# A change to a kernel

A Trainium2 kernel in raw Bass. Each change is traced through the code before it is run; then its result is given, and at the end why.

## The inputs

From the reference program:

~~~python
D_MODEL = 1024
BATCH = 1
SEQ = 256
DEPTH = 1
GRID_W = 64
CTX_LEN = 256
BLK = 128
WINDOW = 128
ROPE_BASE = 10000.0
EPS = 1e-6
NEG = -1e30
A_HEADS = 8
A_KV = 2
A_DH = 64
B_GROUPS = 4
B_DG = 64
B_CHUNK = 128
C_HEADS = 4
C_DQ = 32
C_DV = 64
D_MIX = A_HEADS * A_DH + B_GROUPS * B_DG + C_HEADS * C_DV
OFF_AQ = 0
OFF_AK = OFF_AQ + A_HEADS * A_DH
OFF_AV = OFF_AK + A_KV * A_DH
OFF_BU = OFF_AV + A_KV * A_DH
OFF_BV = OFF_BU + B_GROUPS * B_DG
OFF_CQ = OFF_BV + B_GROUPS * B_DG
OFF_CK = OFF_CQ + C_HEADS * 2 * C_DQ
OFF_CV = OFF_CK + C_HEADS * 2 * C_DQ
D_IN = OFF_CV + C_HEADS * C_DV
MOE_GROUPS = 4
MOE_PER_GROUP = 4
N_EXPERTS = MOE_GROUPS * MOE_PER_GROUP
MOE_TOPK = 2
D_EXPERT = 512
DEPTH_2 = 2
HEAD_DIM = 64
ROPE_DIM = HEAD_DIM // 4
ROPE_THETA = 500000.0
Q_BLOCK = 128
NEG_INF = -1e30
RMS_EPS = 1e-6
NSA_HEADS = 4
NSA_CMP_LEN = 32
NSA_CMP_STRIDE = 16
NSA_CMP_HIDDEN = 128
NSA_SEL_LEN = 64
NSA_SEL_TOPK = 16
NSA_WINDOW = 512
NSA_FORCE_SCORE = 1e4
FOX_HEADS = 6
def setup_inputs(seed=0):
    out = dict(first_inputs(seed))
    for name, value in second_inputs(seed + 1).items():
        if name != "x":
            out[name + "_2"] = value
    return out
def setup_inputs(seed=0):
    import zlib
    import numpy as np
    out = dict(_drawn_inputs(seed))
    spreads = {}
    factors = {'b_ada': 6.269,
     'g_mix': 8.0,
     'sink': 8.0,
     'bs_tok': 8.0,
     'g_tok': 8.0,
     'lam_q1': 64.0,
     'lam_k1': 8.0,
     'lam_q2': 8.0,
     'lam_k2': 8.0,
     'g_sub': 64.0,
     'g_ffn': 8.0,
     'b_rg': 8.0,
     'b_re': 27.483,
     'g_final': 106.017,
     'norm_g_2': 10.852,
     'nsa_cmp_pe_2': 64.0,
     'ada_b_2': 5.283,
     'nsa_cmp_w1_2': 3.788,
     'nsa_cmp_w2_2': 3.224,
     'fox_f_bias_2': 3.517}
    for name, (base, spread) in spreads.items():
        noise = np.random.default_rng([zlib.crc32(name.encode()), seed]).standard_normal(out[name].shape)
        drawn = base * np.exp(spread * noise) if base else spread * noise
        out[name] = jnp.asarray(drawn.astype(out[name].dtype))
    for name, factor in factors.items():
        out[name] = (out[name] * factor).astype(out[name].dtype)
    return out
~~~

## The kernel

This version passes the check below. Parts that the changes do not touch are left out, as marked.

~~~python
from contextlib import ExitStack
import numpy as np
import concourse.bass as bass
from concourse import mybir
F32 = mybir.dt.float32
F32R = mybir.dt.float32r
BF16 = mybir.dt.bfloat16
ACT = mybir.ActivationFunctionType
ALU = mybir.AluOpType
AX = mybir.AxisListType
P = 128
S = 256
# ... lines 13 to 34 left out
NSA_H, DIL_H, FOX_H, HD = 4, 6, 6, 64
# ... lines 36 to 41 left out
C_VC, C_VS, C_VW, C_FQ, C_FK, C_FV, C_DV, C_G, C_F = 1280, 1344, 1408, 1472, 1856, 2240, 2624, 3008, 3020
# ... lines 43 to 45 left out
T_DQ, T_DK, T_NQ, T_SW, T_WS, T_CV, T_FQ, T_FK = 0, 3, 6, 8, 9, 10, 11, 14
T_SCALED = {0, 1, 2, 6, 7, 11, 12, 13}
NTB = len(T_COLS)
# ... lines 49 to 63 left out
EARLY_HALVES = 16
SPLIT_HALVES = ()
QKV_HALVES = (26, 27)
FFN_HALVES = {(0, 0): (16, 10), (0, 1): (28, 10), (1, 0): (38, 10), (1, 1): (48, 0)}
GATE_AT = (4, 5)
assert FFN_HALVES[0, 1][0] >= B1_HALVES + 16 and FFN_HALVES[1, 1][0] == N_HALVES
def columns(fields):
    at, n = {}, 0
    for name, width in fields:
        at[name] = slice(n, n + width)
        n += width
    return at, n
S1, S1_W = columns([("c", 8), ("cc", 8), ("c2", 8), ("gmix", 8), ("gffn", 8), ("wr", 160), ("br", 20),
                    ("sink", 8), ("lam", 128), ("gtok", 256), ("gsub", 64), ("ws", 512), ("bs", 4),
                    ("bada", 48 + 72 * LAYERS)])
S2, S2_W = columns([("pe", 32), ("w2", 192), ("ng", 24), ("fb", 6)])
K1, K1_W = columns([("id", 128), ("ones", 128), ("tri", 128), ("cosA", 64), ("sinA", 64), ("cosC", 32), ("sinC", 32),
                    ("cos2", 16), ("sin2", 16), ("code", 20), ("iota", 128), ("g128", 4), ("b128", 5), ("gidx", 4), ("cmpm", 32), ("cmp01", 32), ("cmpno", 2), ("half", 2), ("eps", 2)])
class Signal:
    def __init__(self, sem, per=1, base=0):
        self.sem, self.per, self.base = sem, per, base
        self.up = (sem, 1)
    def at(self, k=0, layer=0):
        return self.sem, self.base + layer * self.per + (k + 1)
def bass_network(nc, W, AD, x_in, ctx_in, s1_in, s2_in, k1_in, masks_in, gf_in, out):
    with ExitStack() as ctx:
        def sb(name, shape, dt=F32):
            return ctx.enter_context(nc.sbuf_tensor(name, shape, dt))
        def sem(name):
            return ctx.enter_context(nc.semaphore(name))
        def sig(name, per=1):
            return Signal(sem(name), per)
        raw = sb("raw", [P, RING, UNIT])
        whi = sb("whi", [P, RING, UNIT], F32R)
        wlo = sb("wlo", [P, RING, UNIT], F32R)
        ada = sb("ada", [P, 2, UNIT])
        acc = sb("acc", [P, 2, 512])
        xs = sb("xs", [P, NT, D])
        xn = sb("xn", [P, NT, D])
        hhi = sb("hhi", [P, DC, S], F32R)
# ... lines 104 to 110 stand in the diff
        k1 = sb("k1", [P, K1_W])
        masks = sb("masks", [P, 4, 512], BF16)
        idb = sb("idb", [P, P], BF16)
        zb = sb("zb", [P, 512], BF16)
        mod1 = sb("mod1", [P, 4 * B1_HALVES])
        modc = sb("modc", [P, 16])
        mod2 = sb("mod2", [P, 4 * B2_HALVES])
        am = sb("am", [P, 8])
        am2 = sb("am2", [P, 8])
        gcol = sb("gcol", [P, 8])
        st = sb("st", [P, 16])
        rh = sb("rh", [P, 8, 20], F32R)
        rl = sb("rl", [P, 8, 20], F32R)
        sm = sb("sm", [P, 256])
        cs = sb("cs", [P, 24])
        z_at = nc.sbuf_base
        Z = sb("Z", [P, 10752])
        ZR = nc.alloc_sbuf_tensor_at("ZR", [P, 10752], F32R, offset=z_at)
        goi = sb("goi", [P, 1], mybir.dt.int32)
        PS = ctx.enter_context(nc.psum_tensor("PS", [P, 8, 512], F32))
        ident, ones, tri = k1[:, K1["id"]], k1[:, K1["ones"]], k1[:, K1["tri"]]
        def z(a, n):
            return Z[:, a:a + n]
        ntmp = z(0, 1024).rearrange("p (c n) -> p c n", c=8)
        first_tmp = z(0, 1024).rearrange("p (b n) -> p b n", b=2)
        diag = z(1024, 1024).rearrange("p (c n) -> p c n", c=8)
        gfin = z(2048, 1024)
        ytmp = z(8704, 2048).rearrange("p (t n) -> p t n", t=2)
        qf = z(3072, 2048).rearrange("p (t n) -> p t n", t=2)
        hs = z(3072, 512).rearrange("p (c n) -> p c n", c=2)
        hf = z(9216, 1024).rearrange("p (b c n) -> p b c n", b=2, c=2)
        hid_hi = zr[:, 0, :, :].rearrange("p (b c) n -> p b c n", b=4)
        hid_lo = zr[:, 1, :, :].rearrange("p (b c) n -> p b c n", b=4)
        pj = z(0, 4096).rearrange("p (t n) -> p t n", t=2)
        pc = z(4096, 1536).rearrange("p (t n) -> p t n", t=2)
        aq = z(5632, 1024).rearrange("p (b n) -> p b n", b=4)
        ak = [z(6656, 512).rearrange("p (s n) -> p s n", s=2), xn[:, :, 768:1024]]
        cq = z(7168, 512).rearrange("p (b n) -> p b n", b=2)
        ck = z(7680, 1024).rearrange("p (b n) -> p b n", b=2)
        pr = z(8704, 1024).rearrange("p (b n) -> p b n", b=2)
# ... lines 151 to 153 left out
        tb = z(6144, NTB * S).rearrange("p (b n) -> p b n", b=NTB)
# ... lines 155 to 204 left out
        def conv_hi(act, c, e=0):
# ... lines 206 to 215 left out
            nc.scalar.activation(whi[:, s], src, ACT.Copy).then_inc(hi_ready, 1)
# ... lines 217 to 306 left out
        def square_act(act, N, k, l, t, src, dst, x_at=None):
            if x_at:
                act.wait_ge(*x_at)
            nc.scalar.activation(dst[:, t], src[:, t], ACT.Square, scale=D ** -0.5,
                                 accum_out=st[:, t:t + 1]).then_inc(*N.ss.up)
        def scale_act(act, N, k, l, src, dst):
            act.wait_ge(*N.rstd.at(2 * k + 1, l))
            nc.scalar.activation(dst[:, 1], src[:, 1], ACT.Copy, scale=st[:, 5:6]).then_inc(*N.scaled[1].up)
# ... lines 315 to 337 left out
        def spread_act(act, N, k, l, t, hi, shift, banks, am_):
# ... lines 339 to 343 left out
            for c in range(4):
                nc.scalar.activation(ntmp[:, c], PS[:, banks[t][0], c * P:(c + 1) * P], ACT.Identity,
                                     scale=am_[:, c:c + 1], bias=shift[:, c:c + 1])
            act.drain()
            nc.scalar.activation(hi[:, 0:4, t * P:(t + 1) * P], ntmp[:, 0:4], ACT.Copy).then_inc(*N.hi.up)
            act.wait_ge(*N.fullB.at(n, l))
            nc.scalar.activation(hi[:, 4:8, t * P:(t + 1) * P], ntmp[:, 4:8], ACT.Copy).then_inc(*N.hi.up)
        def factors_dve(dve, N, scale, g, am_):
            nc.vector.scalar_tensor_tensor(am_[:, :], scale, 1.0, g, ALU.add, ALU.mult).then_inc(*N.am.up)
# ... lines 353 to 364 left out
        def split_act(act, turned, hi_sig, base, n, l):
            for b in range(n):
                act.wait_ge(*turned.at(base + b, l))
                nc.scalar.activation(hhi[:, 2 * b:2 * b + 2].rearrange("p c n -> p (c n)"), PS[:, b],
                                     ACT.Copy).then_inc(*hi_sig.up)
# ... lines 370 to 386 left out
        def gate_act(act, N, k, l, bank):
            act.wait_ge(*N.row_mm.at(k, l))
            nc.scalar.activation(row[:, :], PS[:, bank:bank + 2].rearrange("p b n -> p (b n)"), ACT.Copy).then_inc(*N.row.up)
# ... lines 390 to 402 left out
        def gate_half_act(act, N, k, l, i, bank):
            act.wait_ge(*(N.row_mm.at(k, l) if i else gate_half_mm.at(k // 2)))
            nc.scalar.activation(row[:, 512 * i:512 * i + 512], PS[:, bank], ACT.Copy).then_inc(*(N.row.up if i else gate_half_row.up))
# ... lines 406 to 411 left out
        def gate_up(pe, g, j, c0, E0):
            wh, wl = (w.rearrange("p (k n) -> p k n", k=DC) for w in unit(pe, at_gate(c0, g) + j, E0))
            for f in range(2):
                for k in range(DC):
                    w = slice(f * P, (f + 1) * P)
# ... lines 417 to 466 left out
        def act_hi(act, g, c0, E0, h0):
            if g < HEAD:
                act.wait_ge(*turned_at(g, h0))
                nc.scalar.activation(hid_hi[:, g].rearrange("p c n -> p (c n)"), PS[:, 2 * g], ACT.Copy).then_inc(hhi_done, 1)
# ... lines 471 to 474 left out
            nc.scalar.activation(hid_hi[:, hid(g)], hf[:, g % 2], ACT.Copy).then_inc(hhi_done, 1)
# ... lines 476 to 491 left out
        def hidden_pe(pe, c0, E0, h0, halves, k, l, between):
# ... lines 493 to 518 left out
            for g in range(2, FFN_GROUPS):
# ... lines 520 to 536 left out
                if inside and g in GATE_AT:
                    gate_half_pe(pe, N2, k, l, GATE_AT.index(g), 2 * (1 - g % 2))
# ... lines 539 to 557 left out
        def hidden_act(act, c0, E0, h0, nh, k, l):
# ... lines 559 to 564 left out
            for g in range(1, FFN_GROUPS):
# ... lines 566 to 572 left out
                elif g < TAIL:
                    conv_hi(act, c + 1 + RING, E0)
                    act_hi(act, g, c0, E0, h0)
                    if gate_inside(k, l) and g in GATE_AT:
                        gate_half_act(act, N2, k, l, GATE_AT.index(g), 2 * (1 - g % 2))
# ... lines 578 to 666 left out
        TURNS = [(pc[:, :, 0:P], None, 1.0), (pj[:, :, OFF_AK:OFF_AK + P], None, 1.0)]
# ... lines 668 to 677 left out
        diag1, fin = ZW[:, 0:1024].rearrange("p (c n) -> p c n", c=8), ZW[:, 1024:2048]
# ... lines 679 to 735 left out
        def slots(b):
            return slice(P * (b % 2), P * (b % 2) + P)
# ... lines 738 to 766 left out
        def moe_down_pe(pe, n):
# ... lines 768 to 771 left out
            for q in range(2):
                wh, wl = (w.rearrange("p (k n) -> p k n", k=2) for w in unit(pe, moe_down(n) + q))
                for k in range(2):
                    c = 2 * q + k
                    for half in range(2):
                        w = slice(half * 512, half * 512 + 512)
# ... lines 778 to 792 left out
        def moe_scatter_pe(pe, t, tiles):
            for b in tiles:
                pe.wait_ge(*part_lo.at(2 * b + 1))
                for half in range(2):
                    w = slice(half * 512, half * 512 + 512)
# ... lines 798 to 802 left out
        def moe_pe(pe):
# ... lines 804 to 840 left out
            for half in range(2):
                w = slice(half * 512, half * 512 + 512)
# ... lines 843 to 848 left out
            for half in range(2):
                w = slice(half * 512, half * 512 + 512)
# ... lines 851 to 857 left out
        def moe_spread_act(act, b):
            act.wait_ge(*x_mm.at(2 * b))
            for c in range(4):
                nc.scalar.activation(xg[:, 0, c * P:(c + 1) * P], PS[:, X_BANK[0], c * P:(c + 1) * P], ACT.Identity,
                                     scale=am[:, c:c + 1], bias=mod1[:, 24 + c:25 + c])
            act.drain()
            nc.scalar.activation(hhi[:, 0:4, slots(b)], xg[:, 0].rearrange("p (c n) -> p c n", c=4), ACT.Copy).then_inc(*x_hi.up)
            act.wait_ge(*xg_made.at(b))
            nc.scalar.activation(hhi[:, 4:8, slots(b)], xg[:, 1].rearrange("p (c n) -> p c n", c=4), ACT.Copy).then_inc(*x_hi.up)
# ... lines 867 to 877 left out
        def moe_part_act(act, b):
            for half in range(2):
# ... lines 880 to 883 left out
                w = slice(half * 512, half * 512 + 512)
                nc.scalar.activation(part_hi[b][:, w], PS[:, 4 + half], ACT.Copy).then_inc(*part_made.up)
        def moe_part_dve(dve, b):
            for half in range(2):
                w = slice(half * 512, half * 512 + 512)
# ... lines 889 to 891 left out
        def moe_act(act):
            for n in range(MOE_N):
# ... lines 894 to 903 left out
                if n:
                    act.wait_ge(*h_turned.at(n - 1))
                    nc.scalar.activation(he_hi.rearrange("p c n -> p (c n)"), PS[:, 2], ACT.Copy).then_inc(hhi_done, 1)
                conv_hi(act, c + 2 + RING)
                conv_hi(act, c + 3 + RING)
                if n == 0:
                    act.wait_ge(*pick_turned.at(0))
                    for i, bank in enumerate(X_BANK):
                        nc.scalar.activation(zrf[:, 1024 + 512 * i:1536 + 512 * i], PS[:, bank], ACT.Copy)
                    nc.scalar.activation(picked[4], PS[:, 5, 256:512], ACT.Copy).then_inc(*pick_out.up)
# ... lines 914 to 921 left out
            nc.scalar.activation(he_hi.rearrange("p c n -> p (c n)"), PS[:, 2], ACT.Copy).then_inc(hhi_done, 1)
# ... lines 923 to 1041 left out
        def pe_block1(pe):
# ... lines 1043 to 1203 left out
            def router(t):
                ts = slice(t * P, (t + 1) * P)
# ... lines 1206 to 1216 left out
        def act_block1(act):
# ... lines 1218 to 1220 left out
            nc.scalar.activation(rh[:, :, :], s1[:, w0:w0 + 160].rearrange("p (k n) -> p k n", k=8),
                                 ACT.Copy).then_inc(*router_hi.up)
            act.wait_ge(x_landed, 16)
            first_norm_act(act, 0, xs, xn)
            for n, v in enumerate((0, 1, 3)):
# ... lines 1226 to 1228 left out
                nc.scalar.activation(crow[0:2, 512 * v:512 * v + 512], PS[0:2, 6 + v % 2, :], ACT.Copy).then_inc(*ada_rows_out.up)
# ... lines 1230 to 1236 left out
            for f, (u, src) in enumerate(EARLY):
                if (u, src) in KEPT:
                    act.wait_ge(*proj_mm.at(KEPT.index((u, src))))
# ... lines 1240 to 1242 left out
                nc.scalar.activation(dst, PS[:, f % 6].rearrange("p (t n) -> p t n", t=2), ACT.Copy).then_inc(*proj_out.up)
# ... lines 1244 to 1246 left out
            def turned_out(i, bank):
                _, dst, scale = TURNS[i]
                act.wait_ge(*t1_mm.at(i))
                if i < 2:
                    for kv in range(2):
                        r = slice(64 * kv, 64 * kv + 64)
                        ins = nc.scalar.activation(ak[kv][r, i], PS[r, bank, 0:256], ACT.Copy)
                    ins.then_inc(*t1_out.up)
                    return
                if i not in (8, 11):
                    nc.scalar.activation(dst, PS[:, bank, 0:256], ACT.Copy, scale=scale).then_inc(*t1_out.up)
# ... lines 1258 to 1260 left out
                for j in range(4):
                    q = slice(32 * j, 32 * j + 32)
                    ins = nc.scalar.activation(CQZ[4 * (i == 11) + j][q], PS[q, bank, 0:256].rearrange("p (t n) -> p t n", t=2),
                                               ACT.Copy, scale=scale)
                ins.then_inc(*t1_out.up)
            def y1_split(j):
                c, bank = Y1_PAIRS[j]
                act.wait_ge(*y1_turned.at(j))
                nc.scalar.activation(hhi[:, c:c + 2].rearrange("p c n -> p (c n)"), PS[:, bank], ACT.Copy).then_inc(*y1_hi.up)
# ... lines 1270 to 1273 left out
            for i in range(PASSES + 1):
# ... lines 1275 to 1281 left out
                if i >= 1:
# ... lines 1283 to 1286 left out
                    nc.scalar.activation(pt[:, p % 2], PS[:, 2 + p % 2], ACT.Copy).then_inc(*pt_out.up)
                if B_TURNS.get(i - 1, (0, 0))[1]:
# ... lines 1289 to 1291 left out
                    nc.scalar.activation(pj[:, :, o:o + 256], PS[:, 7].rearrange("p (t n) -> p t n", t=2),
                                         ACT.Copy).then_inc(*proj_out.up)
# ... lines 1294 to 1305 left out
                if i - 1 in ROW_TURNS:
                    h = ROW_TURNS[i - 1]
                    act.wait_ge(*(N1.row_mm.at(0) if h else row_half_mm.at(0)))
                    nc.scalar.activation(row[:, 512 * h:512 * h + 512], PS[:, 7], ACT.Copy).then_inc(*(N1.row.up if h else row_half.up))
# ... lines 1310 to 1324 left out
        def square_q(act, t):
            act.wait_ge(*N2.x_new.at(t))
            nc.scalar.activation(row[:, :] if t else acc[:, :, :].rearrange("p a n -> p (a n)"), qf[:, t], ACT.Square, scale=D ** -0.5,
# ... lines 1328 to 1347 left out
        def first_norm_act(act, k, src, dst):
            for t in range(NT):
                nc.scalar.activation(dst[:, t], src[:, t], ACT.Square, scale=D ** -0.5,
                                     accum_out=st[:, t:t + 1]).then_inc(*N1.ss.up)
                if t == 0:
                    act.wait_ge(*N1.rstd.at(2 * k))
                    nc.scalar.activation(dst[:, 0], src[:, 0], ACT.Copy, scale=st[:, 4:5]).then_inc(*N1.scaled[0].up)
# ... lines 1355 to 1365 left out
        def first_spread_act(act, k, hi, shift, bank, am_):
            act.wait_ge(*N1.am.at(k))
            for b in range(4):
                act.wait_ge(*N1.turned.at(4 * k + b))
                for c in range(2):
                    ins = nc.scalar.activation(hi[:, 2 * b + c], PS[:, bank + b, c * 256:(c + 1) * 256], ACT.Identity,
                                               scale=am_[:, 2 * b + c:2 * b + c + 1], bias=shift[:, 2 * b + c:2 * b + c + 1])
                ins.then_inc(*N1.hi.up)
            act.wait_ge(*N1.lo.at(4 * k + 1))
            for c in range(2):
                ins = nc.scalar.activation(first_tmp[:, 1, c * 256:(c + 1) * 256], PS[:, bank + 3, c * 256:(c + 1) * 256],
                                           ACT.Identity, scale=am_[:, 6 + c:7 + c], bias=shift[:, 6 + c:7 + c])
# ... lines 1378 to 1642 left out
                nc.vector.tensor_tensor(qf[:, t], xs[:, t], gfin, ALU.mult).then_inc(*N2.x_new.up)
        def final_norm(dve, k, t, dst, done):
            dve.wait_ge(gf_landed, 16 * (k + 1))
            dve.wait_ge(*N3.rstd.at(2 * k + t))
            nc.vector.scalar_tensor_tensor(dst[:, t], xs[:, t], st[:, 4 + t:5 + t], gfin, ALU.mult, ALU.mult).then_inc(*done.up)
        N2 = Norm("n2", 3)
        names = {"q_out": 12, "rope2": 1, "fox_abs": 1, "fox_ln": 1, "fox_log": 1, "cum_mm": 1, "cum_out": 1, "cum_turned": 1,
                 "fox_rows": 1, "tb_mm": 17, "tb_act": 9, "tb_dve": 8, "cb_made": 1, "cb_hi": 1, "cb_lo": 1,
                 "hid_made": 1, "ck_mm": 1, "ck_out": 1, "cs_mm": 1, "cs_sub": 1, "zeroed": 1, "hid_turned": 1, "hid_act": 1, "oc_out": 1, "sig_done": 3, "y_half": 1, "cs_exp": 1, "cs_done": 1, "cp_mm": 1,
                 "cp_out": 1, "oc_mm": 1, "s2_mm": 20, "negmax2": 20, "exp2": 20, "p2_turned": 20, "pt2_out": 20, "pv2": 20,
                 "ya_done": 1, "lse_sub": 1, "lse_exp": 1, "m_out": 12, "y2_turned": 7, "y2_hi": 7,
                 "y2_lo": 7, "dil_mm": 2, "br_out": 6, "y2_made": 3}
        B = {n: sig(n, per) for n, per in names.items()}
        PASSES2 = 20
        FILL_BANK = (4, 5, 6, 4, 5)
        MERGED_BANK = (0, 2, 6, 7)
        ORDER2 = [10, 8, 9, 6, 7, 0, 1, 2, 3, 4, 5] + list(range(11, 17))
        nm2, den2, rd2, fz, fe, lf, ge, fac = (sm[:, 0:40], sm[:, 40:80], sm[:, 80:120], sm[:, 120:132], sm[:, 132:144],
                                               sm[:, 144:156], sm[:, 156:180], sm[:, 180:256])
        ac = acc[:, :, :].rearrange("p a n -> p (a n)")
        ct, e16, hidc, kcs, vcs, m8, s8, r8, lnd, lmx, lsm = (
            ac[:, 512:768].rearrange("p (t n) -> p t n", t=2), ac[:, 128:256], ac[:, 256:288], ac[:, 320:336],
            ac[0:16, 336:400], ac[:, 400:408], ac[:, 408:416], ac[:, 416:424], ac[:, 424:436], ac[:, 436:440], ac[:, 440:444])
        w8 = [ac[:, 448 + 8 * i:456 + 8 * i] for i in range(3)]
        lw = ac[:, 480:492]
        cb = a2[:, 1024:2048]
        cb_hi, cb_lo = (zr[:, i, 0:4].rearrange("p c n -> p (c n)") for i in range(2))
        hidt = ac[:, 768:896]
        pc2 = qj[0:16, :, C_FQ:C_FQ + 512]
        oc_part = ac[:, 512:1024]
        tbf = tb.rearrange("p b n -> p (b n)")
        nsa_part = [tbf[:, 6 * S:8 * S], tbf[:, 8 * S:10 * S]]
        yb_hi, yb_lo = zr[:, 0], zr[:, 1]
        dil_part = [tbf[:, b * S:b * S + S] for b in (2, 3, 4)]
        G = [qj[:, :, 256 * f:256 * f + 256] for f in range(5)] + [qj[:, :, C_FQ + 256 * f:C_FQ + 256 * f + 256] for f in range(3)]
        G += [s1[:, 512 * f:512 * f + 512].rearrange("p (t n) -> p t n", t=2) for f in range(2)]
        G += [xn[:, :, 768:1024], oc_part.rearrange("p (t n) -> p t n", t=2)]
        ATT_GATES = {3 * (h // 2) + h % 2: (5 + h // 2, h % 2) for h in range(12)}
        FF0, QK0 = LAYER0, LAYER0 + FFN_UNITS
        CM0 = QK0 + 15
        BR0 = QK0 + 26
# ... lines 1684 to 1700 stand in the diff
            return {(t, 4 * b): N2.lo.at(4 * k + 2 * t + b, l) for t in range(NT) for b in range(2)}
        def pe_layer(pe, l):
            E0 = l * (LAYER_UNITS // RING)
            if l == 0:
                norm_pe(pe, N2, 0, 0, 0, xn, TB)
                pe.wait_ge(*N1.x_new.at(3))
            hidden_pe(pe, FF0, E0, l * (2 * FFN_GROUPS) + MOE_N, FFN_HALVES[l, 0], 0, l, lambda: norm_pe(pe, N2, 1, l, 0, xn, TB))
            for t in range(NT):
                for j in range(3):
                    if t == 0 and j == 2:
                        norm_pe(pe, N2, 1, l, 1, xn, TB)
                    ins = project(unit(pe, QK0 + j, E0), hhi, hlo, QB[j], (t,), None if j else lo_at(1, l))
                    if t:
                        ins.then_inc(unit_used, 1)
                    if t + j == 0:
                        gate_pe(pe, N2, 1, l, 2)
            def turn_blocks(a, b):
                for i in range(a, b):
                    if i >= 4:
                        pe.wait_ge(*(B["tb_act"] if i % 2 == 0 else B["tb_dve"]).at(i // 2 - 2, l))
                    for t in range(NT):
                        c = T_COLS[ORDER2[i]]
                        ins = nc.tensor.transpose(PS[:, 2 + i % 4, t * P:(t + 1) * P], qj[:, t, c:c + P], ident)
                    ins.then_inc(*B["tb_mm"].up)
            for j in range(3, 12):
                pe.wait_ge(*B["q_out"].at(j - 3, l))
                project(unit(pe, QK0 + j, E0), hhi, hlo, QB[j % 3]).then_inc(unit_used, 1)
                if l == 0 and j in (6, 10):
                    half_sum(pe, QKV_HALVES[j // 10], 7)
                if j == 7:
                    pe.wait_ge(*B["rope2"].at(0, l))
                    pe.wait_ge(*N2.row.at(1, l))
                if j in TURNS_AT:
                    pe.wait_ge(*B["q_out"].at(j - 1, l))
                    turn_blocks(*TURNS_AT[j])
            def gate_unit(f, bank, tile=None):
                ins = project(unit(pe, CG[f], E0), hhi, hlo, bank, range(NT) if tile is None else (tile,))
                if tile != 0:
                    ins.then_inc(unit_used, 1)
            pe.wait_ge(*B["tb_act"].at(7, l))
            def turn_two(src, c0, bank):
                for c in range(2):
                    for t in range(NT):
                        o = c * 256 + t * P
                        ins = nc.tensor.transpose(PS[:, bank, o:o + P], src[:, t, (c0 + c) * P:(c0 + c + 1) * P], ident)
                ins.then_inc(*B["y2_turned"].up)
            gate_unit(0, 4)
            pe.wait_ge(*B["tb_dve"].at(7, l))
            pe.wait_ge(*B["fox_log"].at(0, l))
            nc.tensor.matmul(PS[:, 3, 0:6], tri, lf[:, 0:6], start=True, stop=True)
            nc.tensor.matmul(PS[:, 3, 6:12], ones, lf[:, 0:6], start=True, stop=False)
            nc.tensor.matmul(PS[:, 3, 6:12], tri, lf[:, 6:12], start=False, stop=True).then_inc(*B["cum_mm"].up)
            gate_unit(1, 5)
            pe.wait_ge(*B["cum_out"].at(0, l))
            for t in range(NT):
                ins = nc.tensor.transpose(PS[:, 3, (1 + t) * P:(2 + t) * P], ct[:, t], ident)
            ins.then_inc(*B["cum_turned"].up)
            pe.wait_ge(*B["q_out"].at(11, l))
            gate_unit(2, 6)
            if l == 0:
                pe.wait_ge(*ada_out.at(QKV_HALVES[1] - PE_HALVES))
            pe.wait_ge(*B["cb_lo"].at(0, l))
            for u in range(2):
                wh, wl = (w.rearrange("p (t n) -> p t n", t=16) for w in unit(pe, CM0 + u, E0))
                for t in range(16):
                    c = slice((16 * u + t) * 32, (16 * u + t) * 32 + 32)
                    ins = mm3(PS[0:32, 7, 0:P], cb_hi[:, c], cb_lo[:, c], wh[:, t], wl[:, t], u + t == 0, u + t == 16)
                ins.then_inc(unit_used, 1)
            pe.wait_ge(*B["m_out"].at(0, l))
            gate_unit(3, 4, 0)
            pe.wait_ge(*B["tb_act"].at(8, l))
            pe.wait_ge(*B["hid_act"].at(0, l))
            nc.tensor.transpose(PS[:, 2, 0:P], hidt, ident).then_inc(*B["hid_turned"].up)
            gate_unit(3, 4, 1)
            pe.wait_ge(*B["hid_made"].at(0, l))
            w2 = s2_all[:, l, S2["w2"]]
            nc.tensor.matmul(PS[:, 1, 0:16], w2[:, 0:128], hidc[:, 0:16], start=True, stop=True)
            nc.tensor.matmul(PS[0:16, 0, 0:64], hidc[:, 16:32], w2[:, 128:192], start=True, stop=True).then_inc(*B["ck_mm"].up)
            pe.wait_ge(*B["m_out"].at(1, l))
            gate_unit(4, 5, 0)
# ... lines 1781 to 1790 stand in the diff
            pe.wait_ge(*B["cs_done"].at(0, l))
            for i in range(8):
                ins = nc.tensor.transpose(PS[0:16, 6 + i // 4, (i % 4) * P:(i % 4 + 1) * P], e16[:, 16 * i:16 * i + 16], ident)
            ins.then_inc(*B["cp_mm"].up)
            pe.wait_ge(*B["cp_out"].at(0, l))
            for i in range(8):
                ins = nc.tensor.matmul(PS[:, 7, 64 * i:64 * i + 64], pc2[:, i // 4, P * (i % 4):P * (i % 4) + P], vcs, start=True, stop=True)
            ins.then_inc(*B["oc_mm"].up)
            pe.wait_ge(mask_in, 32)
            pe.wait_ge(*B["fox_rows"].at(0, l))
            for i in range(PASSES2 + 2):
                if i < PASSES2:
                    q, k, mk, _ = pass2(i)
                    if i >= 2:
                        pe.wait_ge(*B["exp2"].at(i - 2, l))
                    nc.tensor.matmul(PS[:, i % 2], idb[:, :], masks[:, mk], start=True, stop=False, skip_group_check=True)
                    for t in range(NT):
                        o = PS[:, i % 2, 256 * t:256 * t + P * (t + 1)]
                        if i >= 14:
                            nc.tensor.matmul(o, fl[:, i - 14, t * P:(t + 1) * P], fr[:, 0:P * (t + 1)], start=False,
                                             stop=False, skip_group_check=True)
                        ins = nc.tensor.matmul(o, q[:, t * P:(t + 1) * P], k[:, 0:P * (t + 1)], start=False, stop=t == 1,
                                               skip_group_check=True)
                    ins.then_inc(*B["s2_mm"].up)
                if 1 <= i <= PASSES2:
                    p = i - 1
                    pe.wait_ge(*B["exp2"].at(p, l))
                    if p >= 2:
                        pe.wait_ge(*B["pt2_out"].at(p - 2, l))
                    for n, c in enumerate((0, 256, 384)):
                        ins = nc.tensor.transpose(PS[:, 2 + p % 2, n * P:(n + 1) * P], pr2[:, p % 2, c:c + P], ident)
                    ins.then_inc(*B["p2_turned"].up)
                if i >= 2:
                    p = i - 2
                    pe.wait_ge(*B["pt2_out"].at(p, l))
                    if p in (0, 4):
                        pe.wait_ge(*B["m_out"].at(3 + p // 4, l))
                    if p == 12:
                        pe.wait_ge(*B["ya_done"].at(0, l))
                    bank, slot, v = FILL_BANK[p // 4], (p % 4) * 2, pass2(p)[3]
# ... lines 1831 to 1865 left out
            for half in range(2):
                for t in range(NT):
                    o, w = slice(t * P, (t + 1) * P), slice(half * 512, half * 512 + 512)
# ... lines 1869 to 1872 left out
                turn_two(mg, 2 * j, MERGED_BANK[j])
            turn_merged(0)
            turn_merged(1)
            pe.wait_ge(*B["y2_lo"].at(3, l))
            out_rows(pe, WO0, E0, 0, 0)
            turn_merged(2)
            turn_merged(3)
            pe.wait_ge(*B["y2_lo"].at(4, l))
            out_rows(pe, WO0, E0, 1, 0, (0,))
            pe.wait_ge(*B["y2_lo"].at(6, l))
            out_rows(pe, WO0, E0, 0, 1).then_inc(unit_used, 1)
            out_rows(pe, WO0, E0, 1, 0, (1,))
            out_rows(pe, WO0, E0, 2, 0)
            out_rows(pe, WO0, E0, 3, 0).then_inc(*B["y_half"].up)
            out_rows(pe, WO0, E0, 1, 1).then_inc(unit_used, 1)
            out_rows(pe, WO0, E0, 2, 1).then_inc(unit_used, 1)
            norm_pe(pe, N2, 2, l, 0, xn, TB)
            out_rows(pe, WO0, E0, 3, 1).then_inc(unit_used, 1)
            hidden_pe(pe, FF1, E0, l * (2 * FFN_GROUPS) + MOE_N + FFN_GROUPS, FFN_HALVES[l, 1], 2, l,
                      lambda: norm_pe(pe, N2, 0, l + 1, 0, xn, TB) if l + 1 < LAYERS else None)
        def shift2(k, l):
            return mod2[:, 72 * l + 24 * k:72 * l + 24 * k + 8]
        def x2_at(k, l):
            return [N2.x_new.at(2 * k + t, l) for t in range(NT)]
        def act_layer(act, l):
            E0 = l * (LAYER_UNITS // RING)
            if l == 0:
                spread_act(act, N2, 0, 0, 0, hhi, shift2(0, 0), TB, am)
                square_q(act, 1)
                scale_act(act, N2, 0, 0, qf, xn)
                spread_act(act, N2, 0, 0, 1, hhi, shift2(0, 0), TB, am)
            hidden_act(act, FF0, E0, l * (2 * FFN_GROUPS) + MOE_N, FFN_HALVES[l, 0][1], 0, l)
            norm_act(act, N2, 1, l, shift2(1, l), QK0, E0, x2_at(1, l))
            def gate_out(f, bank, conv=True):
                act.wait_ge(unit_used, E0 * 3 + (CG[f] + 1))
                nc.scalar.activation(G[f], PS[:, bank].rearrange("p (t n) -> p t n", t=2), ACT.Copy).then_inc(*B["m_out"].up)
                if conv:
                    conv_hi(act, CG[f] + RING, E0)
            def turned_out(a, b):
                for i in range(a, b):
# ... lines 1913 to 1920 stand in the diff
                u = QKV_ORDER[j]
                act.wait_ge(unit_used, E0 * 3 + (QK0 + j + 1))
                nc.scalar.activation(qj[:, :, u * 256:u * 256 + 256], PS[:, QB[j % 3]].rearrange("p (t n) -> p t n", t=2),
                                     ACT.Copy).then_inc(*B["q_out"].up)
                conv_hi(act, QK0 + j + RING, E0)
                if j == 3:
                    act.wait_ge(*B["fox_abs"].at(0, l))
                    nc.scalar.activation(ge.rearrange("p (t n) -> p t n", t=2), qj[:, :, C_G:C_F], ACT.Exp, scale=-1.0)
                    nc.scalar.activation(fe, fe, ACT.Exp, scale=-1.0)
                    act.drain()
                    nc.scalar.activation(fe, fe, ACT.Ln, bias=1.0).then_inc(*B["fox_ln"].up)
                if j in TURNS_AT:
                    turned_out(*TURNS_AT[j])
            conv_hi(act, CG[0] + RING, E0)
            gate_out(0, 4, False)
            act.wait_ge(*B["cb_made"].at(0, l))
            nc.scalar.activation(cb_hi, cb, ACT.Copy).then_inc(*B["cb_hi"].up)
            conv_hi(act, CG[1] + RING, E0)
            gate_out(1, 5, False)
            gate_out(2, 6)
            conv_hi(act, CM0 + RING, E0)
            conv_hi(act, CM0 + 1 + RING, E0)
            act.wait_ge(unit_used, E0 * 3 + (CM0 + 2))
            nc.scalar.activation(hidt[0:32, :], PS[0:32, 7, 0:P], ACT.Silu).then_inc(*B["hid_act"].up)
            gate_out(3, 4)
            act.wait_ge(*B["cs_sub"].at(0, l))
            nc.scalar.activation(e16, e16, ACT.Exp).then_inc(*B["cs_exp"].up)
            gate_out(4, 5, False)
            act.wait_ge(*B["cp_mm"].at(0, l))
            nc.scalar.activation(pc2, PS[0:16, 6:8], ACT.Copy).then_inc(*B["cp_out"].up)
            conv_hi(act, CG[4] + RING, E0)
            for i in range(PASSES2 + 1):
                if i < PASSES2:
                    act.wait_ge(*B["negmax2"].at(i, l))
                    if i >= 2:
                        act.wait_ge(*B["p2_turned"].at(i - 2, l))
                    if i == 17:
                        act.wait_ge(*B["lse_sub"].at(0, l))
                        nc.scalar.activation(lw, lw, ACT.Exp).then_inc(*B["lse_exp"].up)
                    for t in range(NT):
                        n = 2 * i + t
                        o = slice(256 * t, 256 * t + P * (t + 1))
# ... lines 1963 to 1968 left out
                if i >= 1:
                    p = i - 1
                    act.wait_ge(*B["p2_turned"].at(p, l))
                    if p >= 2:
                        act.wait_ge(*B["pv2"].at(p - 2, l))
                    nc.scalar.activation(pt2[:, p % 2, 0:384], PS[:, 2 + p % 2, 0:384], ACT.Copy).then_inc(*B["pt2_out"].up)
                if done[1]:
                    conv_hi(act, CG[done[0]] + RING, E0)
            def split_hi(i, bank, dst):
                act.wait_ge(*B["y2_turned"].at(i, l))
                nc.scalar.activation(dst.rearrange("p c n -> p (c n)"), PS[:, bank], ACT.Copy).then_inc(*B["y2_hi"].up)
            split_hi(0, 6, yb_hi[:, 0:2])
            split_hi(1, 4, yb_hi[:, 2:4])
            for f in range(2):
                nc.scalar.activation(G[f], G[f], ACT.Sigmoid)
            split_hi(2, 5, yb_hi[:, 4:6])
            act.wait_ge(unit_used, E0 * 3 + (CG[11] + 1))
            nc.scalar.activation(G[11], PS[:, 7].rearrange("p (t n) -> p t n", t=2), ACT.Sigmoid).then_inc(*B["m_out"].up)
            conv_hi(act, CG[11] + RING, E0)
            for b in range(3):
                for f in range(2 if b == 0 else 4 * b, min(4 * b + 4, 11)):
                    ins = nc.scalar.activation(G[f], G[f], ACT.Sigmoid)
                ins.then_inc(*B["sig_done"].up)
            for u in range(2):
                conv_hi(act, BR0 + u + RING, E0)
            for j in range(4):
                split_hi(3 + j, MERGED_BANK[j], hhi[:, 2 * j:2 * j + 2])
            conv_hi(act, BR0 + 2 + RING, E0)
            conv_hi(act, WO0 + RING, E0)
            norm_act(act, N2, 2, l, shift2(2, l), FF1, E0, x2_at(2, l))
            hidden_act(act, FF1, E0, l * (2 * FFN_GROUPS) + MOE_N + FFN_GROUPS, FFN_HALVES[l, 1][1], 2, l)
            if l + 1 < LAYERS:
                norm_act(act, N2, 0, l + 1, shift2(0, l + 1), FF1 + FFN_UNITS, E0, x2_at(0, l + 1))
        def pool_layer(pool, l):
            for k in range(3):
                if not gate_inside(k, l):
                    gate_pool(pool, N2, k, l)
                if k or l:
                    norm_pool(pool, N2, k, l)
                if gate_inside(k, l):
# ... lines 2009 to 2014 stand in the diff
                    nc.gpsimd.memset(fl, 0.0)
                    nc.gpsimd.memset(ct, 0.0)
                    nc.gpsimd.memset(hidt, 0.0)
                    nc.gpsimd.memset(fr, 1.0).then_inc(*B["zeroed"].up)
        def layer_gate(dve, k, l):
            gate_dve(dve, N2, mod2[:, 72 * l + 24 * k + 16:72 * l + 24 * k + 24], 1.0 if k == 1 else 0.5)
        def dve_prepare(dve, k, l):
            dve.drain()
            factors_dve(dve, N2, mod2[:, 72 * l + 24 * k + 8:72 * l + 24 * k + 16], s2_all[:, l, S2["ng"]][:, 8 * k:8 * k + 8], am)
            if not gate_inside(k, l):
                layer_gate(dve, k, l)
        def dve_layer(dve, l):
            E0 = l * (LAYER_UNITS // RING)
            if l == 0:
                spread_dve(dve, N2, 0, 0, 0, hhi, hlo, shift2(0, 0), TB, am)
                for t in range(NT):
                    conv_lo(dve, LAYER0 + 1 + t)
                for t in range(NT):
                    dve.wait_ge(*N3.rstd.at(t))
                    nc.vector.tensor_scalar(xs[:, t], qf[:, t], st[:, 12 + t:13 + t], None, ALU.mult)
                spread_dve(dve, N2, 0, 0, 1, hhi, hlo, shift2(0, 0), TB, am)
            hidden_dve(dve, FF0, E0, l * (2 * FFN_GROUPS) + MOE_N, FFN_HALVES[l, 0], 0, l)
            dve_prepare(dve, 1, l)
            norm_dve(dve, N2, 1, l, shift2(1, l), QK0, E0, [(y_sum, l * 4 + 3 + t) for t in range(NT)])
            def turned_out(a, b):
                for i in range(a, b):
# ... lines 2041 to 2048 stand in the diff
                nc.vector.tensor_tensor(fz2, qj[:, :, C_F:C_F + 6], mid(s2_all[:, l, S2["fb"]], [P, 2, 6]), ALU.add)
                dve.drain()
                nc.vector.tensor_scalar(fe, fz, -1.0, None, ALU.mult)
                dve.drain()
                nc.vector.tensor_tensor(fe, fe, fz, ALU.max).then_inc(*B["fox_abs"].up)
            def fox_log():
                dve.wait_ge(*B["fox_ln"].at(0, l))
                nc.vector.scalar_tensor_tensor(lf, fz, 0.0, fe, ALU.min, ALU.subtract).then_inc(*B["fox_log"].up)
                nc.vector.tensor_scalar(ge, ge, 1.0, None, ALU.add)
                dve.drain()
                nc.vector.reciprocal(ge, ge)
            def rotate():
                dve.wait_ge(*B["q_out"].at(5, l))
                x = qj[:, :, 0:N_ROT * HD].rearrange("p t (h r) -> p t h r", r=HD)
                c, s_ = (k1[:, K1[n]].rearrange("p (t n) -> p t n", t=2).unsqueeze(2).to_broadcast([P, 2, N_ROT, 8])
                         for n in ("cos2", "sin2"))
                rope(dve, nc.vector, (x[:, :, :, 0:8], x[:, :, :, 8:16]), c, s_,
                     [rt2[:, i] for i in range(4)]).then_inc(*B["rope2"].up)
            for j in range(12):
                conv_lo(dve, QK0 + j + RING, E0)
                if j == 2:
                    fox_start()
                if j == 4:
                    fox_log()
                if j == 5:
                    rotate()
                if l == 0 and 1 <= j <= 8:
                    v, n = QKV_HALVES[(j - 1) // 4], 2 * ((j - 1) % 4)
                    if n == 6 and v > QKV_HALVES[0]:
                        half_out(dve, v - 1, 7)
                    half_step(dve, v, n)
                    half_step(dve, v, n + 1)
                if j in TURNS_AT:
                    turned_out(*TURNS_AT[j])
            if l == 0:
                half_out(dve, QKV_HALVES[1], 7)
            dve.wait_ge(*B["zeroed"].at(0, l))
            dve.wait_ge(*B["tb_act"].at(0, l))
            cb3 = cb.rearrange("p (t n) -> p t n", n=32)
            kcv = tb[:, T_CV].rearrange("p (n t) -> p t n", t=16)
            for kv in range(2):
                r = slice(64 * kv, 64 * kv + 64)
# ... lines 2091 to 2113 left out
            nc.vector.tensor_copy(kcs, PS[:, 1, 0:16])
# ... lines 2115 to 2230 left out
            def gated(b, j, bank, dst):
                cols = slice(256 * (j % 2), 256 * (j % 2) + 256)
# ... lines 2233 to 2248 left out
            def merged(j):
                c = slice(256 * j, 256 * j + 256)
                nc.vector.tensor_tensor(mg[:, :, c], mg[:, :, c], mt2[1][:, :, c], ALU.add).then_inc(*B["br_out"].up)
            def last_gated(j):
                for t in range(NT):
                    c = slice(256 * (j % 2), 256 * (j % 2) + 256)
# ... lines 2255 to 2283 left out
        block = ctx.enter_context(nc.Block())
        @block.sync
# ... lines 2286 to 2341 left out
        @block.tensor
# ... lines 2343 to 2346 left out
        @block.scalar
# ... lines 2348 to 2353 left out
        @block.vector
# ... lines 2355 to 2358 left out
        @block.gpsimd
# ... lines 2360 to 2420 left out
def kernel(**inputs):
# ... lines 2422 to 2460 left out
    put = lambda name, v: s1.__setitem__((slice(None), S1[name]), v)
# ... lines 2462 to 2493 left out
~~~

## The check

Each version is built for the chip and then run in the instruction-level simulator with its race detector on. The run must end, and the outputs must be finite and agree with the reference within bounds. A version can fail by a data race, a semaphore race, a deadlock, NaN or inf, wrong values, a read of memory that it has not written, or a refusal by the build. The simulator fills memory that was never written with NaN and refuses most reads of bytes that still belong to an earlier tile. The race detector takes semaphore waits and drains, with what follows from them, as order. Queue order serves between TensorE's matmuls and transposes, except in the row-tile case below; on another engine it does not order a compute instruction's write after an earlier compute instruction's read, whatever the distance. It also counts as data races, when nothing orders them, two engines on one PSUM bank and 32-partition quadrant, reads included; two matmuls from different row tiles of one tiling mode into one bank and quadrant; and two Pool instructions in which different Q7 cores both read or both write the same 16 partitions, the cores being counted from each operand's start partition. A wait on an engine's compute instruction covers its earlier compute instructions. Most reads of SBUF or PSUM bytes last written under another tensor's name are refused, padding included.

## Change 1, to the kernel above

~~~diff
--- before.py
+++ after.py
@@ -104,7 +104,7 @@
         hlo = sb("hlo", [P, DC, S], F32R)
         zr_at = nc.sbuf_base
         zr = sb("zr", [P, 2, DC, S], F32R)
-        ZW = nc.alloc_sbuf_tensor_at("ZW", [P, 2048], F32, offset=zr_at)
+        ZW = nc.alloc_sbuf_tensor_at("ZW", [P, 4096], F32, offset=zr_at)
         row = sb("row", [P, D])
         s1 = sb("s1", [P, S1_W])
         s2_all = sb("s2_all", [P, LAYERS, S2_W])
@@ -1684,17 +1684,19 @@
         QB = (0, 1, 6)
         CG = [QK0 + 12 + f + (2 if f >= 3 else 0) for f in range(12)]
         WO0, FF1 = BR0 + 3, QK0 + MIX_UNITS
+        Q_BLOCKS = sorted(T_SCALED)
+        q_odd = [ZW[:, 2048 * a + 1024 + 256 * b:2048 * a + 1280 + 256 * b] for a in range(2) for b in range(4)]
+        def q_of(block, h):
+            return q_odd[Q_BLOCKS.index(block)] if h % 2 else tb[:, block]
         def pass2(p):
             if p < 8:
                 h = p % 4
-                r = slice(64 * (h % 2), 64 * (h % 2) + 64)
                 k = (T_SW if h % 2 == 0 else T_WS) if p < 4 else (T_WS if h % 2 == 0 else T_SW)
-                return tb[r, T_NQ + h // 2], tb[r, k], 0, C_VS if p < 4 else C_VW
+                return q_of(T_NQ + h // 2, h), tb[:, k], 0, C_VS if p < 4 else C_VW
             h = p - 8 if p < 14 else p - 14
-            r = slice(64 * (h % 2), 64 * (h % 2) + 64)
             if p < 14:
-                return tb[r, T_DQ + h // 2], tb[r, T_DK + h // 2], 1 + h // 2, C_DV + 64 * h
-            return tb[r, T_FQ + h // 2], tb[r, T_FK + h // 2], 0, C_FV + 64 * h
+                return q_of(T_DQ + h // 2, h), tb[:, T_DK + h // 2], 1 + h // 2, C_DV + 64 * h
+            return q_of(T_FQ + h // 2, h), tb[:, T_FK + h // 2], 0, C_FV + 64 * h
         def y_slot(first, n):
             return xn[:, :, first:first + 64 * n].rearrange("p t (h n) -> p h t n", h=n)
         def lo_at(k, l):
@@ -1781,10 +1783,9 @@
             pe.wait_ge(*B["ck_out"].at(0, l))
             pe.wait_ge(*B["m_out"].at(2, l))
             for h in range(NSA_H):
-                r = slice(64 * (h % 2), 64 * (h % 2) + 64)
                 for t in range(NT):
                     o = 128 + 16 * ((h // 2) * 2 + t)
-                    ins = nc.tensor.matmul(PS[:, 6 + h % 2, o:o + 16], tb[r, T_NQ + h // 2, t * P:(t + 1) * P], kcs[r, :],
+                    ins = nc.tensor.matmul(PS[:, 6 + h % 2, o:o + 16], q_of(T_NQ + h // 2, h)[:, t * P:(t + 1) * P], kcs,
                                            start=True, stop=True)
             ins.then_inc(*B["cs_mm"].up)
             gate_unit(4, 5, 1)
@@ -1913,8 +1914,12 @@
                     if i % 2 == 0:
                         act.wait_ge(*B["tb_mm"].at(i, l))
                         k = ORDER2[i]
-                        nc.scalar.activation(tb[:, k], PS[:, 2 + i % 4, 0:256], ACT.Copy,
-                                             scale=HD ** -0.5 if k in T_SCALED else 1.0).then_inc(*B["tb_act"].up)
+                        if k in T_SCALED:
+                            nc.scalar.activation(tb[0:64, k], PS[0:64, 2 + i % 4, 0:256], ACT.Copy, scale=HD ** -0.5)
+                            nc.scalar.activation(q_of(k, 1)[64:128], PS[64:128, 2 + i % 4, 0:256], ACT.Copy,
+                                                 scale=HD ** -0.5).then_inc(*B["tb_act"].up)
+                        else:
+                            nc.scalar.activation(tb[:, k], PS[:, 2 + i % 4, 0:256], ACT.Copy).then_inc(*B["tb_act"].up)
             for j in range(12):
                 if j == 3:
                     gate_act(act, N2, 1, l, 2)
@@ -2009,6 +2014,13 @@
                     pool.wait_ge(*N2.lo.at(4 * k + 3, l))
                     gate_pool(pool, N2, k, l)
                 if k == 1:
+                    pool.drain()
+                    for b, n in ((T_DQ, 3), (T_NQ, 2), (T_FQ, 3)):
+                        nc.gpsimd.memset(tb[64:128, b:b + n], 0.0)
+                    pool.drain()
+                    for a in range(2):
+                        nc.gpsimd.memset(ZW[0:64, 2048 * a + 1024:2048 * a + 2048], 0.0)
+                    pool.drain()
                     if l == 0:
                         pool.wait_ge(*ada_sum.at(QKV_HALVES[-1] - PE_HALVES))
                     nc.gpsimd.memset(cb, 0.0)
@@ -2041,8 +2053,12 @@
                     if i % 2:
                         dve.wait_ge(*B["tb_mm"].at(i, l))
                         k = ORDER2[i]
-                        nc.vector.tensor_scalar(tb[:, k], PS[:, 2 + i % 4, 0:256], HD ** -0.5 if k in T_SCALED else 1.0, None,
-                                                ALU.mult).then_inc(*B["tb_dve"].up)
+                        if k in T_SCALED:
+                            nc.vector.tensor_scalar(tb[0:64, k], PS[0:64, 2 + i % 4, 0:256], HD ** -0.5, None, ALU.mult)
+                            nc.vector.tensor_scalar(q_of(k, 1)[64:128], PS[64:128, 2 + i % 4, 0:256], HD ** -0.5, None,
+                                                    ALU.mult).then_inc(*B["tb_dve"].up)
+                        else:
+                            nc.vector.tensor_scalar(tb[:, k], PS[:, 2 + i % 4, 0:256], 1.0, None, ALU.mult).then_inc(*B["tb_dve"].up)
             def fox_start():
                 dve.wait_ge(*B["q_out"].at(0, l))
                 fz2 = fz.rearrange("p (t n) -> p t n", t=2)
~~~

### Trace

1. Hunks in order.
- ZW grows from 2048 to 4096 columns at `zr_at`. `zr` is [P,2,8,256] = 4096 words, so ZW now ends where `zr` ends and reserves no new bytes.
- `q_odd` is eight 256-column slices, at ZW 1024..2047 (a=0) and 3072..4095 (a=1). `pass2` returns 128-partition operands.
- The four-head compressed-score loop uses `q_of(...)` and full `kcs`, still writing banks 6 and 7.
- ScalarE's even-i evacuation of banks 2 and 4 splits into `tb[0:64, k]` and `q_of(k, 1)[64:128]`.
- Pool at k==1 gains drains, three memsets of `tb[64:128]` and two of `ZW[0:64]`.
- VectorE's odd-i evacuation of banks 3 and 5 splits the same way.

2. Indices. `sorted(T_SCALED)` is 0,1,2,6,7,11,12,13, eight entries matching 2×4 slices. DQ0..2 and NQ0 land at 1024..2047; NQ1 and FQ0..2 land at 3072..4095. T_DQ=0 (3), T_NQ=6 (2) and T_FQ=11 (3) in the memsets are the same eight blocks. In Z words these are 6144..6911, 7680..8191 and 8960..9727.

3. Are the products the same? An even head reads `tb[:, block]`: partitions 0..63 hold scaled q, 64..127 hold zero. An odd head reads `q_odd`: zeros in 0..63, q in 64..127. The key block k keeps both halves, and the zero half removes the wrong head. Pass 0 is T_NQ with T_SW and pass 1 is T_NQ odd with T_WS, as before. Pass 8 uses T_DQ and T_DK; pass 19 is h=5, T_FQ+2 odd, at index 7, ZW 3840..4095. Values agree provided every key row is finite.

4. Could a key half be unwritten, so that 0×NaN enters? All 17 blocks of `ORDER2` go through transposes of 128 columns, and unscaled blocks are evacuated as `tb[:, k]` on all partitions. For `kcs`, `w2[:, 0:128]` as stationary gives 128 output rows, and `nc.vector.tensor_copy(kcs, PS[:, 1, 0:16])` copies all 128. The old code read `kcs[r, :]` at both halves, so the second half already held the second copy. No NaN source here.

5. Are the zeros in place before TensorE reads? Pool's order is tb memsets, drain, ZW memsets, drain, then cb, fl, ct, hidt and `fr ... then_inc(*B["zeroed"].up)`. VectorE executes `dve.wait_ge(*B["zeroed"].at(0, l))` ahead of its cb work; `cb_made` leads to ScalarE's `cb_hi`. TensorE executes `pe.wait_ge(*B["cb_lo"].at(0, l))` before the CM0 matmuls, and the first score matmul comes later. The VectorE code between lies in left-out lines, but it reads the cb memset before `zeroed`, and the chain names lead through it. That closes the read side.

6. And the q halves? The unsignalled first instruction is followed on the same engine by the one with `then_inc`, and a wait on the later one covers the earlier. Counts stay at 9 tb_act (i=0,2..16) and 8 tb_dve. TensorE waits `tb_act.at(7)`, `tb_dve.at(7)`, then `tb_act.at(8)` before compressed scores. Bank reuse at i>=4 waits for the same counters, so both half reads precede the next transpose.

7. Does a ScalarE or VectorE write meet a Pool memset? These evacuations can run before `zeroed`. For scaled blocks they touch tb partitions 0..63 and ZW partitions 64..127; Pool touches tb 64..127 and ZW 0..63. The bytes are disjoint.

8. Pool cores. A memset at partition 64 uses cores counted from 64, so different cores from those a 128-partition memset uses there. Drains stand before the tb group, between it and the ZW group, and before `memset(cb)`. Inside each group the start and count are equal, so one core keeps its partitions. The Trainium skill says consecutive Pool instructions do not order the cores; the drains supply the order in the checker's terms. Memset into SBUF is legal on Pool.

9. Later overlap inside zr. `cb_hi`/`cb_lo` use `zr[:, i, 0:4]`, columns 0..1023 and 2048..3071, clear of `q_odd`. `yb_hi[:, 4:6]` covers 1024..1535 and overwrites DQ0 and DQ1. ScalarE does `split_hi(2, ...)` only after its loop through i=20, whose last trip waits `p2_turned.at(19)`; TensorE issued every score matmul before that transpose. The wait covers them. `yb_lo` on VectorE is left out; it needs the hi part first.

10. Names. `q_odd` is written under ZW by Pool, ScalarE and VectorE and read under ZW. yb and the second FFN write under zr before reading. The zeros under `tb` are written and read under Z. The refused-name case does not arise in printed lines.

11. Earlier overlap, the hard one. `hid_hi[:, 2]` in FFN 0 occupies zr columns 1024..1535, read by TensorE's down matmuls; `hf` at Z 9216..10239 and `ytmp[0]` at 8704..9727 overlap FQ. Can Pool's memset precede the last reader? `hidden_pe` takes a `between` callback that runs `norm_pe(..., 1, l, 0, ...)`, so token tile 0's norm may run while tile 1's down matmuls still read hid. The opening `pool.drain()` orders only Pool itself. Ahead of it stands `norm_pool(pool, N2, 1, l)`, whose body is left out.

12. What the printed lines say of it. `norm_pool` takes no tile argument and runs once per k, while x_new counts `2 * k + t` for both tiles, and it is skipped exactly at k=0, l=0. That fits Pool's part following both tiles' FFN sums. Had it followed tile 0 only, the ZW memset could race with tile 1's hid reads. The deciding waits are not printed, so this remains open rather than a finding.

13. Other hidden aliases: `fl`, `fr`, `pr2`, `pt2` and `a2` are defined in left-out lines; whether one lies in zr chunks 4..7 cannot be read.

14. Legality. Operands start at partitions 0 and 64 and span 64. Score matmuls now contract over 128 rows at row tile 0, and q and k are both F32. The VectorE form has one PSUM input and an SBUF output.

15. Forecast: a pass is more likely than not. The riskiest new access is Pool's `memset(ZW[0:64, ...])` against FFN 0's hid reads, held only by `norm_pool(pool, N2, k, l)` before it. Should that fall short, a data race would come first; no certain fault was found.

Verdict before the run: it passes the check (chance of passing: 64 in 100).

### Result

The version passed the check. It also gave the right result on a Trainium2 chip.

## Why change 1 passed

A near version failed with a data race:

~~~text
RaceCondition: Serialization hazard (Pool instruction with Q7 core 4 writing SBUF partitions 64-79 then Pool instruction with Q7 core 0 writing SBUF partitions 64-79): the earlier instruction is Pool instruction #74 and engine Pool is only synchronized with Pool instructions through #73 when the current instruction issues; two Q7 cores both reading, or both writing, the same 16 SBUF partitions at the same time can corrupt data and hang the Pool engine (seen on trn2 hardware). Make the Pool engine wait for the earlier instruction's completion before it issues the current one.
Earlier instruction:
[cut]
~~~

From that version to this one:

~~~diff
--- before.py
+++ after.py
@@ -2015,8 +2015,11 @@
                     gate_pool(pool, N2, k, l)
                 if k == 1:
+                    pool.drain()
                     for b, n in ((T_DQ, 3), (T_NQ, 2), (T_FQ, 3)):
                         nc.gpsimd.memset(tb[64:128, b:b + n], 0.0)
+                    pool.drain()
                     for a in range(2):
                         nc.gpsimd.memset(ZW[0:64, 2048 * a + 1024:2048 * a + 2048], 0.0)
+                    pool.drain()
                     if l == 0:
                         pool.wait_ge(*ada_sum.at(QKV_HALVES[-1] - PE_HALVES))
~~~

The place that could most easily have broken is Pool's run of memsets at k==1. Pool's Q7 cores are counted from the operand's start partition, so `tb[64:128, ...]` puts core 0 on partitions 64-79. A full-height operand starting at 0 puts core 4 there. The message states the deciding rule: two cores writing the same 16 partitions need a wait between them. A skill page adds that consecutive Pool instructions are no barrier between cores.

The near version lacks the three `pool.drain()` lines. Its message has core 4 writing 64-79, then core 0, with Pool synchronised only through #73 when #74 is the earlier instruction. Core 0 on 64-79 fits `nc.gpsimd.memset(tb[64:128, b:b + n], 0.0)`. Instruction #74 likely belongs to left-out Pool code before it, such as `norm_pool`, at full height. The opening `pool.drain()` separates that pair.

The later drains close the reverse order: core 0 of the tb memsets, then core 4 of `nc.gpsimd.memset(cb, 0.0)`, cb being likely full height. The ZW memsets use cores 0-3 on partitions 0-63, so they share no partitions with the tb memsets. Removing one drain alone is not run.

The trace in hindsight. Step 8 decided it: it counts cores from 64 and names the drains before the tb group, between the groups and before `memset(cb)`. Step 15 ranked `memset(ZW[0:64, ...])` against FFN 0's hid reads as riskiest, and its "held only by" `norm_pool` is not shown, since `gate_pool` can also precede it and both bodies are left out.

Steps 5, 9, 11, 12 and 13 rested partly on left-out lines. Step 12's argument from the missing tile argument is a guess about waits. The pass leaves no race reported there and no NaN from step 4's zero halves; the chip's right result stands beside it, without showing which wait holds.

To carry over. When a change adds Pool instructions on operands that start at partition 64, count the Q7 cores from each operand's start and look for a Pool drain or completion wait on both sides, against full-height Pool instructions before and after.
